# A change to a kernel

A Trainium2 kernel in raw Bass. Each change is traced through the code before it is run; then its result is given, and at the end why.

## The inputs

From the reference program:

~~~python
D_MODEL = 1024
BATCH = 1
SEQ = 512
DEPTH = 1
MEM_LEN = 256
EPS = 1e-6
CHUNK = 128
A_GROUPS = 4
A_WIDTH = D_MODEL // 2
A_HEAD = A_WIDTH // A_GROUPS
B_WIDTH = D_MODEL // 2
CONV_WIDTH = 3
POOL_WINDOWS = (2, 4, 8, 16)
C_WIDTH = D_MODEL // 2
C_GROUP = C_WIDTH // len(POOL_WINDOWS)
N_BRANCH = 3
IN_SPLITS = (2 * A_WIDTH, 2 * A_WIDTH + 3 * B_WIDTH, 2 * A_WIDTH + 3 * B_WIDTH + C_WIDTH)
IN_COLS = 2 * A_WIDTH + 3 * B_WIDTH + C_WIDTH + N_BRANCH * D_MODEL
XATTN_HEADS = 4
XATTN_HEAD_DIM = D_MODEL // XATTN_HEADS
FFN_HIDDEN = ((-(-8 * D_MODEL // 3) + 255) // 256) * 256
kernel_name = "hybrid_gated_gmlp_conv_pool_xattn_block"
_drawn_inputs = setup_inputs
def setup_inputs(seed: int = 0) -> dict:
    key = jax.random.key(seed)
    ks = jax.random.split(key, 32)
    f32 = jnp.float32
    L, D = DEPTH, D_MODEL
    def nrm(k, shape, fan_in):
        return jax.random.normal(k, shape, f32) * (fan_in ** -0.5)
    def gain(k, shape):
        return 1.0 + 0.02 * jax.random.normal(k, shape, f32)
    def small(k, shape, s=0.02):
        return s * jax.random.normal(k, shape, f32)
    return {
        "x": jax.random.normal(ks[0], (BATCH, SEQ, D), f32),
        "mem": jax.random.normal(ks[1], (BATCH, MEM_LEN, D), f32),
        "g_mix": gain(ks[2], (L, D)),
        "w_in": nrm(ks[3], (L, D, IN_COLS), D),
        "b_gate": small(ks[4], (L, N_BRANCH, D), 0.01),
        "a_ln_g": gain(ks[5], (L, A_WIDTH)),
        "a_ln_b": small(ks[6], (L, A_WIDTH)),
        "a_ws": nrm(ks[7], (L, A_GROUPS, CHUNK, CHUNK), CHUNK),
        "a_bs": gain(ks[8], (L, A_GROUPS, CHUNK)),
        "b_conv": nrm(ks[9], (L, CONV_WIDTH, B_WIDTH), CONV_WIDTH),
        "c_wg": nrm(ks[10], (L, len(POOL_WINDOWS), C_GROUP, C_GROUP), C_GROUP),
        "c_scale": gain(ks[11], (L, C_WIDTH)),
        "w_branch_a": nrm(ks[12], (L, A_WIDTH, D), A_WIDTH),
        "w_branch_b": nrm(ks[13], (L, B_WIDTH, D), B_WIDTH),
        "w_branch_c": nrm(ks[14], (L, C_WIDTH, D), C_WIDTH),
        "w_o": nrm(ks[15], (L, D, D), D),
        "g_xattn": gain(ks[16], (L, D)),
        "g_mem": gain(ks[17], (L, D)),
        "w_xq": nrm(ks[18], (L, D, D), D),
        "w_xkv": nrm(ks[19], (L, D, 2 * D), D),
        "w_xo": nrm(ks[20], (L, D, D), D),
        "g_ffn": gain(ks[21], (L, D)),
        "w_ffn_in": nrm(ks[22], (L, D, 2 * FFN_HIDDEN), D),
        "w_ffn_out": nrm(ks[23], (L, FFN_HIDDEN, D), FFN_HIDDEN),
        "g_final": gain(ks[24], (D,)),
    }
def setup_inputs(seed=0):
    import zlib
    import numpy as np
    out = dict(_drawn_inputs(seed))
    spreads = {}
    factors = {'g_mix': 2.699,
     'b_gate': 8.0,
     'a_ln_g': 8.0,
     'a_ln_b': 22.815,
     'a_bs': 8.0,
     'c_scale': 6.999,
     'g_xattn': 8.0,
     'g_mem': 8.0,
     'g_ffn': 15.335,
     'g_final': 8.145}
    for name, (base, spread) in spreads.items():
        noise = np.random.default_rng([zlib.crc32(name.encode()), seed]).standard_normal(out[name].shape)
        drawn = base * np.exp(spread * noise) if base else spread * noise
        out[name] = __import__('jax').numpy.asarray(drawn.astype(out[name].dtype))
    for name, factor in factors.items():
        out[name] = (out[name] * factor).astype(out[name].dtype)
    return out
~~~

## The kernel

This version passes the check below. Parts that the changes do not touch are left out, as marked.

~~~python
from contextlib import ExitStack
import numpy as np
import concourse.bass as bass
from concourse import mybir
F32 = mybir.dt.float32
F32R = mybir.dt.float32r
ACT = mybir.ActivationFunctionType
ALU = mybir.AluOpType
AX_X = mybir.AxisListType.X
P = 128
D = 1024
S = 512
M = 256
# ... lines 14 to 18 left out
KT = D // P
TT = S // P
MT = M // P
BT = BW // P
HT = HID // P
EPS = 1e-6
PANEL = 2048
SLOTS = 2
PAD = 16
K0 = 0
V0 = K0 + 4
# ... lines 30 to 39 left out
FI0 = XO0 + 4
FO0 = FI0 + HT
PANELS = FO0 + HT // 2
# ... lines 43 to 49 left out
def build(nc, weights, x_in, mem_in, cols_in, sgu_in, wg_in, ln_g_in, ln_b_in, gf_in, out):
    base = -(-nc.sbuf_base // 32) * 32
    def at(name, kib, shape, dt=F32):
        return nc.alloc_sbuf_tensor_at(name, [P] + shape, dt, offset=base + int(kib * 1024))
    raw = at("raw", 0, [SLOTS, PANEL])
    wh = at("wh", 16, [SLOTS, PANEL], F32R)
    wl = at("wl", 32, [SLOTS, PANEL], F32R)
    X = at("X", 48, [KT, S])
    hh = at("hh", 64, [KT, S], F32R)
    hl = at("hl", 80, [KT, S], F32R)
    kh = at("kh", 96, [KT, M], F32R)
    kl = at("kl", 104, [KT, M], F32R)
    vh = at("vh", 112, [MT, D], F32R)
    vl = at("vl", 120, [MT, D], F32R)
    acth = at("acth", 128, [3 * BT, S], F32R)
    actl = at("actl", 152, [3 * BT, S], F32R)
    merged = at("merged", 176, [KT, S])
    memr = at("memr", 176, [KT, M])
    sq = at("sq", 184, [PANEL])
    memh = at("memh", 128, [KT, M], F32R)
    meml = at("meml", 136, [KT, M], F32R)
# ... lines 71 to 80 stand in the diff
    ug = at("ug", 144, [TT, BW])
    ln_g = at("ln_g", 160, [BW])
    ln_b = at("ln_b", 162, [BW])
    wsr = at("wsr", 168, [4, CHUNK])
    wsh = at("wsh", 170, [4, CHUNK], F32R)
    wsl = at("wsl", 172, [4, CHUNK], F32R)
# ... lines 87 to 89 left out
    wgr = at("wgr", 184.5, [4, P])
# ... lines 91 to 104 left out
    rstd_q = at("rstd_q", 200, [S])
    acc2 = at("acc2", 202, [S])
    sqt = at("sqt", 192, [S])
    hidh = at("hidh", 96, [HT, S], F32R)
    hidl = at("hidl", 140, [HT, S], F32R)
    gt = at("gt", 184, [2, S])
    ut = at("ut", 188, [2, S])
    gf = at("gf", 192, [D])
    rstd_f = at("rstd_f", 196, [S])
    outb = at("outb", 48, [TT, D])
# ... lines 115 to 121 stand in the diff
    VM = 4
# ... lines 123 to 128 stand in the diff
            return ctx.enter_context(nc.semaphore(name))
        landed = [sem(f"landed{i}") for i in range(SLOTS)]
        hi_ready, lo_ready = sem("hi_ready"), sem("lo_ready")
        panel_done = sem("panel_done")
        mem_here, x_here, cols_here = sem("mem_here"), sem("x_here"), sem("cols_here")
        ln_here, ws_here, wg_here, gf_here = sem("ln_here"), sem("ws_here"), sem("wg_here"), sem("gf_here")
# ... lines 135 to 144 stand in the diff
        su_tile, su_gelu = sem("su_tile"), sem("su_gelu")
        ws_masked, wsh_ready, wsl_ready = sem("ws_masked"), sem("wsh_ready"), sem("wsl_ready")
        mixed, a_tok, a_fm = sem("mixed"), sem("a_tok"), sem("a_fm")
        acth_ready, actl_ready = sem("acth_ready"), sem("actl_ready")
        gc_even, gc_ready, xi_even, pad_ready, cx_ready, pc_even, zp_ready = (
            sem(n) for n in ("gc_even", "gc_ready", "xi_even", "pad_ready", "cx_ready", "pc_even", "zp_ready"))
        gb_even, pooled, poolh_ready, pooll_ready, pool_lin, c_scaled, wgh_ready, wgl_ready = (
            sem(n) for n in ("gb_even", "pooled", "poolh_ready", "pooll_ready", "pool_lin", "c_scaled", "wgh_ready", "wgl_ready"))
        ga_even, br_tile, merged_ready, mh_ready, ml_ready = (
# ... lines 154 to 166 stand in the diff
        block = ctx.enter_context(nc.Block())
        def col(i):
            return cols[:, i:i + 1]
        def small(i, n=1):
            return sm[:, i:i + n]
        @block.sync
        def _(sp):
            sp.dma_start(memr[:], mem_in).then_inc(mem_here, 16)
            for n in range(SLOTS):
                sp.dma_start(raw[:, n, :], weights[n]).then_inc(landed[n], 16)
            sp.dma_start(X[:], x_in).then_inc(x_here, 16)
            with sp.Fori(1, PANELS // 2) as i:
                for s in range(SLOTS):
                    sp.wait_ge(lo_ready, 2 * i + (s - 1))
                    sp.dma_start(raw[:, s, :], weights[2 * i + s]).then_inc(landed[s], 16)
            sp.wait_ge(lo_ready, PANELS - 2)
            sp.dma_start(raw[:, 0, :], weights[PANELS - 1]).then_inc(landed[0], 16)
            for t in range(TT):
                sp.wait_ge(f_out, 2 * t + 2)
                sp.dma_start(out[t * P:(t + 1) * P, :], outb[:, t, :]).then_inc(stored, 16)
            sp.wait_ge(stored, 16 * TT)
        @block.gpsimd
        def _(pool):
# ... lines 190 to 195 left out
            pool.dma_start(ln_g[:], ln_g_in.to_broadcast([P, BW])).then_inc(ln_here, 16)
            pool.dma_start(ln_b[:], ln_b_in.to_broadcast([P, BW])).then_inc(ln_here, 16)
            pool.dma_start(wsr[:], sgu_in).then_inc(ws_here, 16)
            chain(nc.gpsimd.memset(ident[:], 0.0))
            nc.gpsimd.memset(ones[:], 1.0).then_inc(const_ready, 1)
            nc.gpsimd.memset(cst[:], -0.5).then_inc(const_ready, 1)
            nc.gpsimd.affine_select(out=ident[:], in_=ident[:], compare_op=ALU.not_equal, fill=1.0, base=0,
                                    pattern=[[-1, P]], channel_multiplier=1).then_inc(const_ready, 1)
            pool.wait_ge(const_ready, 3)
            def rsqrt(dst, src, n):
                return nc.gpsimd.tensor_tensor(dst, src, cst[:].to_broadcast([P, n]), ALU.pow)
            def fold(buf, n, last):
                while n > last:
                    n //= 2
                    chain(nc.gpsimd.tensor_tensor(buf[:, 0:n], buf[:, 0:n], buf[:, n:2 * n], ALU.add))
            pool.wait_ge(mem_here, 16)
            chain(nc.gpsimd.tensor_tensor(sq[:], memr[:].rearrange("p k m -> p (k m)"),
                                          memr[:].rearrange("p k m -> p (k m)"), ALU.mult))
            fold(sq, PANEL, 2 * M)
# ... lines 215 to 220 stand in the diff
                chain(nc.gpsimd.tensor_tensor(sq[:], xv, xv, ALU.mult))
                fold(sq, PANEL, 2 * S)
                if half == 0:
                    chain(nc.gpsimd.tensor_tensor(acc_x[:], sq[:, 0:S], sq[:, S:2 * S], ALU.add))
# ... lines 225 to 235 stand in the diff
                                        pattern=[[1, CHUNK]], channel_multiplier=-1).then_inc(ws_masked, 1)
            for t in range(TT):
                pool.wait_ge(sv_var, t + 1)
                rsqrt(small(RS + t), small(VR + t), 1).then_inc(sv_rstd, 1)
            pool.wait_ge(mixed, 4)
            pool.dma_start(wgr[:], wg_in).then_inc(wg_here, 16)
            def sum_squares(ready, done):
                for k in range(KT):
                    pool.wait_ge(ready, k + 1)
                    dst = acc2 if k == 0 else sqt
                    ins = nc.gpsimd.tensor_tensor(dst[:], X[:, k, :], X[:, k, :], ALU.mult)
                    chain(ins)
                    if k:
                        ins = nc.gpsimd.tensor_tensor(acc2[:], acc2[:], sqt[:], ALU.add)
                        if k < KT - 1:
                            chain(ins)
                        else:
# ... lines 253 to 264 stand in the diff
        @block.scalar
        def _(act):
            copy = lambda o, i, **kw: nc.scalar.activation(o, i, ACT.Copy, **kw)
            def split_hi(n):
                act.wait_ge(landed[n % SLOTS], 16 * (n // SLOTS + 1))
                if n >= SLOTS:
                    act.wait_ge(panel_done, n - SLOTS + 1)
                copy(wh[:, n % SLOTS, :], raw[:, n % SLOTS, :]).then_inc(hi_ready, 1)
            act.wait_ge(mem_here, 16)
            act.wait_ge(cols_here, 16)
# ... lines 275 to 290 stand in the diff
                for mt in range(MT):
                    b = (6 if half == 0 else 4) + mt
                    if mt == 0:
                        act.wait_ge(v_even, half + 1)
                    else:
                        act.wait_ge(panel_done, V0 + 2 * half + 2)
                    copy(vh[:, mt, half * S:(half + 1) * S], bank[b][:], scale=small(RM + mt)).then_inc(vh_ready, 1)
                if half == 0:
                    split_hi(V0 + 3)
                    for k in range(KT):
                        act.wait_ge(xs_ready, k + 1)
                        copy(hh[:, k, :], xs[:, k % 4, :], scale=col(C_MIX + k)).then_inc(hh_ready, 1)
            split_hi(SV0 + 1)
            split_hi(SV0 + 2)
            for t in range(TT):
                if t < TT - 1:
                    act.wait_ge(sv_tile, t + 1)
                else:
                    act.wait_ge(panel_done, SV0 + 2)
                nc.scalar.activation(vg[:, t, :], bank[t][:], ACT.Gelu, accum_out=small(SU + t)).then_inc(sv_gelu, 1)
            act.wait_ge(ws_masked, 4)
            copy(wsh[:], wsr[:]).then_inc(wsh_ready, 1)
            split_hi(SU0 + 1)
            for t in range(TT):
                act.wait_ge(sv_centred, t + 1)
                nc.scalar.activation(svh[:, t, :], vg[:, t, :], ACT.Square, accum_out=small(SS + t)).then_inc(sv_squared, 1)
            for t in range(TT):
                act.wait_ge(sv_normed, t + 1)
                copy(svh[:, t, :], vg[:, t, :]).then_inc(svh_ready, 1)
            split_hi(SU0 + 2)
            for t in range(TT):
                if t < TT - 1:
                    act.wait_ge(su_tile, t + 1)
                else:
                    act.wait_ge(panel_done, SU0 + 2)
# ... lines 326 to 397 left out
            def exps(h):
# ... lines 399 to 401 left out
                for t in range(TT):
                    nc.scalar.activation(pr[:, h % 2, t, :], bank[4 + t // 2][:, (t % 2) * M:(t % 2 + 1) * M], ACT.Exp,
                                         bias=small(NB + t), scale=float(HD) ** -0.5,
                                         accum_out=small(SUM + t)).then_inc(exp_ready, 1)
            def pt_hi(h):
                for mt in range(MT):
                    act.wait_ge(probs_t, 2 * h + mt + 1)
                    if h >= 2:
                        act.wait_ge(heads_out, 2 * (h - 2) + 2)
                    copy(pth[:, h % 2, mt, :], bank[6 + mt][:]).then_inc(pth_ready, 1)
            def o_hi(h):
                for t in range(2):
                    act.wait_ge(heads_out, 2 * h + t + 1)
                    copy(oh[:, 2 * h + t, :], bank[6 + t][:]).then_inc(oh_ready, 1)
# ... lines 416 to 435 left out
            o_hi(3)
            for n in range(4):
                if n:
                    split_hi(XO0 + n + 1)
                for t in range(2):
# ... lines 441 to 460 stand in the diff
                if t < TT - 1:
                    act.wait_ge(fo_tile, t + 1)
                else:
                    act.wait_ge(panel_done, PANELS)
                for half in range(2):
                    nc.scalar.activation(dump[:, 2 * t + half, :], bank[(4 + 2 * t + half) % 8][:], ACT.Square,
                                         accum_out=small(FS + 2 * t + half)).then_inc(f_sq, 1)
        @block.vector
        def _(dve):
# ... lines 470 to 477 left out
            def lo(dst, v, hi):
                return V.tensor_tensor(dst, v, f32(hi), ALU.subtract)
            def lo_scaled(dst, v, scale, hi):
                return V.scalar_tensor_tensor(out=dst, in0=v, scalar=scale, in1=f32(hi), op0=ALU.mult, op1=ALU.subtract)
            def split_lo(n):
                dve.wait_ge(hi_ready, n + 1)
                lo(wl[:, n % SLOTS, :], raw[:, n % SLOTS, :], wh[:, n % SLOTS, :]).then_inc(lo_ready, 1)
            dve.wait_ge(cols_here, 16)
            for k in range(KT):
                dve.wait_ge(memh_ready, k + 1)
                lo_scaled(meml[:, k, :], memr[:, k, :], col(C_MEM + k), memh[:, k, :]).then_inc(meml_ready, 1)
# ... lines 489 to 514 stand in the diff
                    b = (6 if half == 0 else 4) + mt
                    dve.wait_ge(vh_ready, 2 * half + mt + 1)
                    cs = slice(half * S, (half + 1) * S)
# ... lines 518 to 527 stand in the diff
                                      hh[:, k - 1, :]).then_inc(hl_ready, 1)
            split_lo(SV0 + 1)
            split_lo(SV0 + 2)
            V.memset(yp[:, :, 0:4], 0.0).then_inc(pad_ready, 1)
            for t in range(TT):
                dve.wait_ge(sv_gelu, t + 1)
                chain(V.tensor_scalar(small(MU + t), small(SU + t), -1.0 / BW, None, ALU.mult))
                V.tensor_scalar(vg[:, t, :], vg[:, t, :], small(MU + t), None, ALU.add).then_inc(sv_centred, 1)
            dve.wait_ge(wsh_ready, 1)
            lo(wsl[:], wsr[:], wsh[:]).then_inc(wsl_ready, 1)
            split_lo(SU0 + 1)
            dve.wait_ge(ln_here, 32)
            for t in range(TT):
                dve.wait_ge(sv_squared, t + 1)
                V.tensor_scalar(small(VR + t), small(SS + t), 1.0 / BW, EPS, ALU.mult, ALU.add).then_inc(sv_var, 1)
            for t in range(TT):
# ... lines 544 to 547 left out
                V.tensor_tensor(vg[:, t, :], vg[:, t, :], ln_b[:], ALU.add).then_inc(sv_normed, 1)
            for t in range(TT):
                dve.wait_ge(svh_ready, t + 1)
                lo(svl[:, t, :], vg[:, t, :], svh[:, t, :]).then_inc(svl_ready, 1)
# ... lines 552 to 554 left out
            for g in range(4):
                dve.wait_ge(mixed, g + 1)
                dve.wait_ge(su_gelu, TT)
                dst = ug[:, :, g * P:(g + 1) * P]
                V.scalar_tensor_tensor(out=dst, in0=bank[4 + g][:].rearrange("p (c d) -> p c d", c=TT),
                                       scalar=col(C_BS + g), in1=dst, op0=ALU.add, op1=ALU.mult).then_inc(a_tok, 1)
            V.memset(zp[:, :, 0:PAD], 0.0).then_inc(pad_ready, 1)
            for n in range(2):
                split_lo(XI0 + n + 1)
                for t in range(2):
                    i = 2 * n + t
                    y, c = yp[:, i % 2, :], cv[:, i, :]
                    dve.wait_ge(xi_even if t == 0 else panel_done, n + 1 if t == 0 else XI0 + n + 1)
# ... lines 568 to 580 left out
            def pool_window(g):
# ... lines 582 to 585 left out
                for lvl in range(g + 1):
                    sh, first = 1 << lvl, (2 << lvl) - 1
                    dst = (wa, wb)[lvl % 2]
# ... lines 589 to 631 left out
            for b in range(3):
                for half in range(2):
# ... lines 634 to 637 left out
                    for t in range(4):
# ... lines 639 to 645 left out
                        dst = merged[:, i, :] if b == 0 else sig[:, t, :]
# ... lines 647 to 654 left out
            def residual_lo(i, gain, first):
                dve.wait_ge(hh_ready, first + i + 1)
                lo_scaled(hl[:, i, :], X[:, i, :], col(gain + i), hh[:, i, :]).then_inc(hl_ready, 1)
            for n in range(4):
                split_lo(WO0 + n + 1)
                for t in range(2):
                    i = 2 * n + t
                    dve.wait_ge(wo_even if t == 0 else panel_done, n + 1 if t == 0 else WO0 + n + 1)
                    V.tensor_tensor(X[:, i, :], bank[2 * (n % 2) + t][:], X[:, i, :], ALU.add).then_inc(x2_ready, 1)
                    residual_lo(i, C_X, KT)
            def q_lo(h):
                for t in range(2):
                    b = 2 * (h % 2) + t
                    dve.wait_ge(q_even if t == 0 else panel_done, h + 1 if t == 0 else Q0 + h + 1)
                    V.tensor_tensor(bank[b][:], bank[b][:], rstd_q[:], ALU.mult).then_inc(q_scaled, 1)
                for t in range(2):
                    dve.wait_ge(qh_ready, 2 * h + t + 1)
                    lo(ql[:, h % 2, t, :], bank[2 * (h % 2) + t][:], qh[:, h % 2, t, :]).then_inc(ql_ready, 1)
            def softmax(h):
# ... lines 674 to 677 left out
                V.tensor_scalar(small(NB, TT), small(MX, TT), -float(HD) ** -0.5, None, ALU.mult).then_inc(max_ready, 1)
                dve.wait_ge(exp_ready, TT * (h + 1))
                chain(V.reciprocal(small(REC, TT), small(SUM, TT)))
                for t in range(TT):
                    V.tensor_scalar(pr[:, h % 2, t, :], pr[:, h % 2, t, :], small(REC + t), None, ALU.mult).then_inc(probs, 1)
            def pt_lo(h):
                for mt in range(MT):
                    dve.wait_ge(pth_ready, 2 * h + mt + 1)
                    lo(ptl[:, h % 2, mt, :], bank[6 + mt][:], pth[:, h % 2, mt, :]).then_inc(ptl_ready, 1)
            def o_lo(h):
                for t in range(2):
                    dve.wait_ge(oh_ready, 2 * h + t + 1)
# ... lines 690 to 697 stand in the diff
            softmax(0)
            split_lo(Q0 + 3)
            q_lo(2)
            pt_lo(0)
            softmax(1)
            o_lo(0)
            split_lo(Q0 + 4)
# ... lines 705 to 714 left out
            for n in range(4):
                if n:
                    split_lo(XO0 + n + 1)
                for t in range(2):
                    i = 2 * n + t
                    dve.wait_ge(xo_even if t == 0 else panel_done, n + 1 if t == 0 else XO0 + n + 1)
# ... lines 721 to 737 stand in the diff
                    dve.wait_ge(u_scaled, it * 2 + (t + 1))
                    dve.wait_ge(silu_ready, it * 2 + (t + 1))
# ... lines 740 to 746 stand in the diff
                dve.wait_ge(f_sq, 2 * t + 2)
                chain(V.tensor_tensor(small(FV + t), small(FS + 2 * t), small(FS + 2 * t + 1), ALU.add))
                V.tensor_scalar(small(FV + t), small(FV + t), 1.0 / D, EPS, ALU.mult, ALU.add).then_inc(f_var, 1)
                dve.wait_ge(f_rstd, t + 1)
                for half in range(2):
                    cs = slice(half * S, (half + 1) * S)
                    V.scalar_tensor_tensor(out=outb[:, t, cs], in0=bank[(4 + 2 * t + half) % 8][:], scalar=small(FR + t),
                                           in1=gf[:, cs], op0=ALU.mult, op1=ALU.mult).then_inc(f_out, 1)
        @block.tensor
        def _(pe):
# ... lines 757 to 760 left out
            def fm_tile(dst, slot, t, rh, rl, ks=range(KT), first=0, ready=None, free=None):
                for k in ks:
                    if ready:
                        pe.wait_ge(ready[0], ready[1] + k + 1)
                    c = slice(k * 256 + t * P, k * 256 + (t + 1) * P)
                    ins = mm3(dst, wh[:, slot, c], wl[:, slot, c], rh(k), rl(k), k == 0, k == KT - 1)
                return ins
            def fm_panel(n, rh, rl, even, free, ready=None, width=S):
                pe.wait_ge(lo_ready, n + 1)
                for t in range(2):
                    if free:
                        pe.wait_ge(*free[t])
                    ins = fm_tile(bank[2 * (n % 2) + t][:, 0:width], n % SLOTS, t, rh, rl, ready=ready)
                    ins.then_inc(even if t == 0 else panel_done, 1)
            def tm_pair(n, banks, lhs, even, before=None):
                for half in range(2):
                    pe.wait_ge(lo_ready, n + half + 1)
                    for t, b in enumerate(banks):
                        if half == 0 and before:
                            before(t)
                        for k in range(4):
                            c = slice(k * S, (k + 1) * S)
                            slot = (n + half) % SLOTS
                            ins = mm3(bank[b][:], *lhs(4 * half + k, t), wh[:, slot, c], wl[:, slot, c],
                                      half == 0 and k == 0, half == 1 and k == 3)
                        if t == len(banks) - 1:
# ... lines 787 to 816 stand in the diff
                fm_panel(GC0 + n, h_hi, h_lo, gc_even, [(sv_gelu, 2 * n + t + 1) for t in range(2)])
            pe.wait_ge(svl_ready, TT)
            pe.wait_ge(wsl_ready, 1)
            for g in range(4):
                pe.wait_ge(su_gelu, g + 1)
                c = slice(g * P, (g + 1) * P)
# ... lines 823 to 841 left out
            def gate_panel(b, half, j):
                slot = (3 * half + j) % 2
                pe.wait_ge(lo_ready, b * 6 + (GA0 + 3 * half + j + 1))
                for t in range(2):
                    pe.wait_ge(low_read, b * 8 + (4 * half + 2 * j + t + 1))
                    ins = fm_tile(bank[2 * j + t][:], slot, t, h_hi, h_lo)
                    ins.then_inc(ga_even if t == 0 else panel_done, 1)
            def branch_panel(b, half):
                slot = (3 * half + 2) % 2
                pe.wait_ge(lo_ready, b * 6 + (GA0 + 3 * half + 3))
                for t in range(4):
# ... lines 853 to 860 left out
                    ins.then_inc(br_tile if t < 3 else panel_done, 1)
# ... lines 862 to 866 left out
            for n in range(4):
                fm_panel(WO0 + n, lambda k: mh[:, k, :], lambda k: ml[:, k, :], wo_even,
                         [(low_read, 4 + 20 + 2 * n + t + 1) if n < 2 else (x2_ready, 2 * (n - 2) + t + 1) for t in range(2)],
                         ready=(ml_ready, 0))
            def q_panel(h):
                n = Q0 + h
                pe.wait_ge(lo_ready, n + 1)
                for t in range(2):
                    pe.wait_ge(*((x2_ready, 2 * (h + 2) + t + 1) if h < 2 else (ql_ready, 2 * (h - 2) + t + 1)))
                    ins = fm_tile(bank[2 * (h % 2) + t][:], n % SLOTS, t, h_hi, h_lo, ready=(hl_ready, KT))
                    ins.then_inc(q_even if t == 0 else panel_done, 1)
# ... lines 878 to 888 stand in the diff
                for t in range(TT):
                    dst = bank[4 + t // 2][:, (t % 2) * M:(t % 2 + 1) * M]
                    for d in range(2):
                        c = slice(t * P, (t + 1) * P)
                        ins = mm3(dst, qh[:, h % 2, d, c], ql[:, h % 2, d, c], kh[:, 2 * h + d, :], kl[:, 2 * h + d, :],
# ... lines 894 to 913 left out
            def out_part(n, ks, done=False):
                pe.wait_ge(lo_ready, XO0 + n + 1)
                for t in range(2):
                    if ks[0] == 0:
                        pe.wait_ge(*((ql_ready, 2 * (n + 2) + t + 1) if n < 2 else (x3_ready, 2 * (n - 2) + t + 1)))
                    ins = fm_tile(bank[2 * (n % 2) + t][:], (XO0 + n) % SLOTS, t, lambda k: oh[:, k, :],
                                  lambda k: ol[:, k, :], ks=ks, ready=(ol_ready, 0))
                    if done:
                        ins.then_inc(xo_even if t == 0 else panel_done, 1)
# ... lines 923 to 946 left out
            def ffn_in(it, first):
                for j in range(2):
                    n = FI0 + j
                    pe.wait_ge(lo_ready, it * 2 + (n + 1))
                    for t in range(2):
                        if first:
                            pe.wait_ge(x3_ready, 4 + 2 * j + t + 1)
                        else:
                            pe.wait_ge(g_scaled if j == 0 else u_scaled, it * 2 + (t - 1))
                        ins = fm_tile(bank[2 * j + t][:], n % SLOTS, t, h_hi, h_lo, ready=(hl_ready, 2 * KT) if first else None)
                        ins.then_inc((gate_even if j == 0 else up_even) if t == 0 else panel_done, 1)
# ... lines 958 to 964 stand in the diff
            for n in range(HT // 2):
                pe.wait_ge(lo_ready, FO0 + n + 1)
                pe.wait_ge(hidl_ready, 2 * n + 2)
                slot = (FO0 + n) % SLOTS
                for t in range(TT):
                    for half in range(2):
# ... lines 971 to 977 stand in the diff
                            elif b < 4:
                                pe.wait_ge(u_scaled, HT)
                        if n == HT // 2 - 2:
                            for k in range(4):
                                nc.tensor.matmul(bank[b][:, k * P:(k + 1) * P], X[:, 4 * half + k, t * P:(t + 1) * P], ident[:],
                                                 start=False, stop=False, skip_group_check=True)
                        for k in range(2):
                            c = slice(k * D + half * S, k * D + (half + 1) * S)
                            r = slice(t * P, (t + 1) * P)
                            ins = mm3(bank[b][:], hidh[:, 2 * n + k, r], hidl[:, 2 * n + k, r], wh[:, slot, c], wl[:, slot, c],
                                      n == 0 and k == 0, n == HT // 2 - 1 and k == 1)
                    if t == TT - 1:
                        ins.then_inc(panel_done, 1)
# ... lines 991 to 1039 left out
~~~

## The check

Each version is built for the chip and then run in the instruction-level simulator with its race detector on. The run must end, and the outputs must be finite and agree with the reference within bounds. A version can fail by a data race, a semaphore race, a deadlock, NaN or inf, wrong values, a read of memory that it has not written, or a refusal by the build. The simulator fills memory that was never written with NaN and refuses most reads of bytes that still belong to an earlier tile.

## Change 1, to the kernel above

~~~diff
--- before.py
+++ after.py
@@ -71,10 +71,7 @@
     xs = at("xs", 184, [4, S])
     acc_m = at("acc_m", 192, [M])
     acc_x = at("acc_x", 194, [S])
-    var_m = at("var_m", 196, [M])
-    var_x = at("var_x", 198, [S])
-    rstd_x = at("rstd_x", 200, [S])
-    rstd_m = at("rstd_m", 202, [M])
+    rstd_m = at("rstd_m", 200, [2 * M])
     vg = at("vg", 192, [TT, BW])
     svh = at("svh", 176, [TT, BW], F32R)
     svl = at("svl", 184, [TT, BW], F32R)
@@ -115,7 +112,7 @@
     ones = at("ones", 204.25, [P])
     ident = at("ident", 204.75, [P])
     cols = at("cols", 205.25, [COLS])
-    sm = at("sm", 205.875, [64])
+    sm = at("sm", 205.875, [96])
     cst = at("cst", 206.25, [1])
     hd = at("hd", 206.5, [PAD])
     RM = 0
@@ -123,6 +120,7 @@
     SU, SS, MU, VR, RS = 8, 12, 16, 20, 24
     MX, NB, SUM, REC = 28, 32, 36, 40
     FS, FV, FR = 44, 52, 56
+    XV, XR, QV, QR, GV, GR = 60, 64, 68, 72, 76, 80
     with ExitStack() as ctx:
         bank = [ctx.enter_context(nc.psum_tensor(f"bank{i}", [P, S], F32)) for i in range(8)]
         def sem(name):
@@ -135,10 +133,12 @@
         const_ready = sem("const_ready")
         pool_step, dve_step, act_step = sem("pool_step"), sem("dve_step"), sem("act_step")
         memh_ready, meml_ready = sem("memh_ready"), sem("meml_ready")
-        acc_m_ready, sums_m, var_m_ready, rstd_m_ready = sem("acc_m_ready"), sem("sums_m"), sem("var_m_ready"), sem("rstd_m_ready")
-        acc_x_ready, sums_x, var_x_ready, rstd_x_ready = sem("acc_x_ready"), sem("sums_x"), sem("var_x_ready"), sem("rstd_x_ready")
+        acc_m_ready, sums_m, var_m_ready, rstd_m_ready, spread_m, spread_m_read = (
+            sem(n) for n in ("acc_m_ready", "sums_m", "var_m_ready", "rstd_m_ready", "spread_m", "spread_m_read"))
+        acc_x_ready, sums_x, var_x_ready, rstd_x_ready, spread_x = (
+            sem(n) for n in ("acc_x_ready", "sums_x", "var_x_ready", "rstd_x_ready", "spread_x"))
         xs_ready, hh_ready, hl_ready = sem("xs_ready"), sem("hh_ready"), sem("hl_ready")
-        k_even, k_scaled, kh_ready, kl_ready = sem("k_even"), sem("k_scaled"), sem("kh_ready"), sem("kl_ready")
+        k_scaled, kh_ready, kl_ready = sem("k_scaled"), sem("kh_ready"), sem("kl_ready")
         v_even, vh_ready, vl_ready = sem("v_even"), sem("vh_ready"), sem("vl_ready")
         sv_tile, sv_gelu, sv_centred, sv_squared, sv_var, sv_rstd, sv_normed, svh_ready, svl_ready = (
             sem(n) for n in ("sv_tile", "sv_gelu", "sv_centred", "sv_squared", "sv_var", "sv_rstd", "sv_normed", "svh_ready", "svl_ready"))
@@ -154,13 +154,13 @@
             sem(n) for n in ("ga_even", "br_tile", "merged_ready", "mh_ready", "ml_ready"))
         low_read = sem("low_read")
         high_read = sem("high_read")
-        wo_even, x2_ready, acc_2, sums_2, var_2, rstd_2 = (
-            sem(n) for n in ("wo_even", "x2_ready", "acc_2", "sums_2", "var_2", "rstd_2"))
+        wo_even, x2_ready, acc_2, sums_2, var_2, rstd_2, spread_2, spread_2_read = (
+            sem(n) for n in ("wo_even", "x2_ready", "acc_2", "sums_2", "var_2", "rstd_2", "spread_2", "spread_2_read"))
         q_even, q_scaled, qh_ready, ql_ready = (sem(n) for n in ("q_even", "q_scaled", "qh_ready", "ql_ready"))
         scores, max_ready, exp_ready, probs, probs_t, pth_ready, ptl_ready, heads_out, oh_ready, ol_ready = (
             sem(n) for n in ("scores", "max_ready", "exp_ready", "probs", "probs_t", "pth_ready", "ptl_ready", "heads_out", "oh_ready", "ol_ready"))
-        xo_even, x3_ready, acc_3, sums_3, var_3, rstd_3 = (
-            sem(n) for n in ("xo_even", "x3_ready", "acc_3", "sums_3", "var_3", "rstd_3"))
+        xo_even, x3_ready, acc_3, sums_3, var_3, rstd_3, spread_3, spread_3_read = (
+            sem(n) for n in ("xo_even", "x3_ready", "acc_3", "sums_3", "var_3", "rstd_3", "spread_3", "spread_3_read"))
         gate_even, up_even, g_scaled, u_scaled, silu_ready, u_prod, hidh_ready, hidl_ready = (
             sem(n) for n in ("gate_even", "up_even", "g_scaled", "u_scaled", "silu_ready", "u_prod", "hidh_ready", "hidl_ready"))
         fo_tile, f_sq, f_var, f_rstd, f_out, stored = (sem(n) for n in ("fo_tile", "f_sq", "f_var", "f_rstd", "f_out", "stored"))
@@ -215,6 +215,8 @@
             chain(nc.gpsimd.tensor_tensor(acc_m[:], sq[:, 0:M], sq[:, M:2 * M], ALU.add))
             nc.gpsimd.tensor_copy(acc_m[:], acc_m[:]).then_inc(acc_m_ready, 1)
             pool.wait_ge(acc_m_ready, 1)
+            pool.wait_ge(var_m_ready, 1)
+            rsqrt(small(RM, MT), small(VM, MT), MT).then_inc(rstd_m_ready, 1)
             pool.wait_ge(x_here, 16)
             for half in range(2):
                 xv = X[:, 4 * half:4 * half + 4, :].rearrange("p k s -> p (k s)")
@@ -225,11 +227,8 @@
                 else:
                     chain(nc.gpsimd.tensor_tensor(sq[:, 0:S], sq[:, 0:S], sq[:, S:2 * S], ALU.add))
                     nc.gpsimd.tensor_tensor(acc_x[:], acc_x[:], sq[:, 0:S], ALU.add).then_inc(acc_x_ready, 1)
-            pool.wait_ge(var_m_ready, 2)
-            rsqrt(rstd_m[:], var_m[:], M).then_inc(rstd_m_ready, 1)
-            rsqrt(small(RM, MT), small(VM, MT), MT).then_inc(rstd_m_ready, 1)
             pool.wait_ge(var_x_ready, 1)
-            rsqrt(rstd_x[:], var_x[:], S).then_inc(rstd_x_ready, 1)
+            rsqrt(small(XR, TT), small(XV, TT), TT).then_inc(rstd_x_ready, 1)
             pool.wait_ge(ws_here, 16)
             for g in range(4):
                 nc.gpsimd.affine_select(out=wsr[:, g, :], in_=wsr[:, g, :], compare_op=ALU.is_ge, fill=0.0, base=0,
@@ -253,12 +252,12 @@
                             ins.then_inc(done, 1)
             sum_squares(x2_ready, acc_2)
             pool.wait_ge(var_2, 1)
-            rsqrt(rstd_q[:], rstd_q[:], S).then_inc(rstd_2, 1)
+            rsqrt(small(QR, TT), small(QV, TT), TT).then_inc(rstd_2, 1)
             sum_squares(x3_ready, acc_3)
             pool.wait_ge(acc_3, 1)
             pool.dma_start(gf[:], gf_in.to_broadcast([P, D])).then_inc(gf_here, 16)
             pool.wait_ge(var_3, 1)
-            rsqrt(rstd_f[:], rstd_f[:], S).then_inc(rstd_3, 1)
+            rsqrt(small(GR, TT), small(GV, TT), TT).then_inc(rstd_3, 1)
             for t in range(TT):
                 pool.wait_ge(f_var, t + 1)
                 rsqrt(small(FR + t), small(FV + t), 1).then_inc(f_rstd, 1)
@@ -275,16 +274,16 @@
             for k in range(KT):
                 copy(memh[:, k, :], memr[:, k, :], scale=col(C_MEM + k)).then_inc(memh_ready, 1)
             split_hi(0)
+            split_hi(K0 + 1)
+            split_hi(K0 + 2)
             for n in range(4):
-                split_hi(K0 + n + 1)
-                for t in range(2):
-                    i = 2 * n + t
-                    act.wait_ge(k_scaled, i + 1)
-                    copy(kh[:, i, :], bank[2 * (n % 2) + t][:, 0:M]).then_inc(kh_ready, 1)
-            act.wait_ge(rstd_m_ready, 2)
+                if n:
+                    split_hi(K0 + n + 2)
+                act.wait_ge(k_scaled, n + 1)
+                copy(kh[:, 2 * n:2 * n + 2, :], bank[n][:].rearrange("p (t m) -> p t m", t=2)).then_inc(kh_ready, 1)
+            act.wait_ge(rstd_m_ready, 1)
             for half in range(2):
                 if half == 0:
-                    split_hi(V0 + 1)
                     split_hi(V0 + 2)
                 else:
                     split_hi(V0 + 4)
@@ -441,20 +440,21 @@
                     i = 2 * n + t
                     act.wait_ge(x3_ready, i + 1)
                     copy(hh[:, i, :], X[:, i, :], scale=col(C_FFN + i)).then_inc(hh_ready, 1)
+            split_hi(FI0 + 1)
             with act.Fori(0, HT // 2) as it:
-                for s in range(2):
-                    slot = (s + 1) % 2
-                    act.wait_ge(landed[slot], it * 16 + 16 * ((FI0 + 1 + s) // 2 + 1))
-                    act.wait_ge(panel_done, it * 2 + (FI0 + s))
-                    copy(wh[:, slot, :], raw[:, slot, :]).then_inc(hi_ready, 1)
-                    if s == 0:
-                        for t in range(2):
-                            act.wait_ge(g_scaled, it * 2 + (t + 1))
-                            nc.scalar.activation(gt[:, t, :], gt[:, t, :], ACT.Silu).then_inc(silu_ready, 1)
+                for t in range(2):
+                    act.wait_ge(g_scaled, it * 2 + (t + 1))
+                    nc.scalar.activation(gt[:, t, :], gt[:, t, :], ACT.Silu).then_inc(silu_ready, 1)
+                act.wait_ge(landed[0], it * 16 + 16 * ((FI0 + 2) // SLOTS + 1))
+                act.wait_ge(panel_done, it * 2 + (FI0 + 1))
+                copy(wh[:, 0, :], raw[:, 0, :]).then_inc(hi_ready, 1)
                 for t in range(2):
                     act.wait_ge(u_prod, it * 2 + (t + 1))
                     copy(hidh[:, it * 2 + t, :], ut[:, t, :]).then_inc(hidh_ready, 1)
-            for n in range(FO0 + 1, PANELS):
+                act.wait_ge(landed[1], it * 16 + 16 * ((FI0 + 3) // SLOTS + 1))
+                act.wait_ge(panel_done, it * 2 + (FI0 + 2))
+                copy(wh[:, 1, :], raw[:, 1, :]).then_inc(hi_ready, 1)
+            for n in range(FO0 + 2, PANELS):
                 split_hi(n)
             dump = raw[:].rearrange("p s (q c) -> p (s q) c", c=S)
             for t in range(TT):
@@ -489,26 +489,24 @@
             split_lo(0)
             split_lo(1)
             dve.wait_ge(sums_m, 1)
-            V.tensor_scalar(var_m[:], bank[4][:, 0:M], 1.0 / D, EPS, ALU.mult, ALU.add).then_inc(var_m_ready, 1)
-            V.tensor_scalar(small(VM, MT), bank[4][:, M:M + MT], 1.0 / D, EPS, ALU.mult, ALU.add).then_inc(var_m_ready, 1)
-            dve.wait_ge(rstd_m_ready, 1)
+            V.tensor_scalar(small(VM, MT), bank[4][:, 0:MT], 1.0 / D, EPS, ALU.mult, ALU.add).then_inc(var_m_ready, 1)
+            split_lo(K0 + 2)
+            dve.wait_ge(spread_m, 1)
+            V.tensor_copy(rstd_m[:], bank[4][:]).then_inc(spread_m_read, 1)
+            dve.wait_ge(spread_m_read, 1)
             for n in range(4):
                 if n:
-                    split_lo(K0 + n + 1)
-                for t in range(2):
-                    i, b = 2 * n + t, bank[2 * (n % 2) + t]
-                    dve.wait_ge(k_even if t == 0 else panel_done, n + 1)
-                    V.tensor_tensor(b[:, 0:M], b[:, 0:M], rstd_m[:], ALU.mult).then_inc(k_scaled, 1)
-                for t in range(2):
-                    i, b = 2 * n + t, 2 * (n % 2) + t
-                    dve.wait_ge(kh_ready, i + 1)
-                    lo(kl[:, i, :], bank[b][:, 0:M], kh[:, i, :]).then_inc(kl_ready, 1)
+                    split_lo(K0 + n + 2)
+                dve.wait_ge(panel_done, K0 + n + 1)
+                V.tensor_tensor(bank[n][:], bank[n][:], rstd_m[:], ALU.mult).then_inc(k_scaled, 1)
+                dve.wait_ge(kh_ready, n + 1)
+                lo(kl[:, 2 * n:2 * n + 2, :], bank[n][:].rearrange("p (t m) -> p t m", t=2),
+                   kh[:, 2 * n:2 * n + 2, :]).then_inc(kl_ready, 1)
             for half in range(2):
                 if half == 0:
-                    split_lo(V0 + 1)
                     split_lo(V0 + 2)
                     dve.wait_ge(sums_x, 1)
-                    V.tensor_scalar(var_x[:], bank[0][:], 1.0 / D, EPS, ALU.mult, ALU.add).then_inc(var_x_ready, 1)
+                    V.tensor_scalar(small(XV, TT), bank[0][:, 0:TT], 1.0 / D, EPS, ALU.mult, ALU.add).then_inc(var_x_ready, 1)
                 else:
                     split_lo(V0 + 4)
                 for mt in range(MT):
@@ -518,10 +516,10 @@
                     lo_scaled(vl[:, mt, cs], bank[b][:], small(RM + mt), vh[:, mt, cs]).then_inc(vl_ready, 1)
                 if half == 0:
                     split_lo(V0 + 3)
-                    dve.wait_ge(rstd_x_ready, 1)
+                    dve.wait_ge(spread_x, 1)
                     for k in range(KT + 1):
                         if k < KT:
-                            V.tensor_tensor(xs[:, k % 4, :], X[:, k, :], rstd_x[:], ALU.mult).then_inc(xs_ready, 1)
+                            V.tensor_tensor(xs[:, k % 4, :], X[:, k, :], bank[0][:], ALU.mult).then_inc(xs_ready, 1)
                         if k:
                             dve.wait_ge(hh_ready, k)
                             lo_scaled(hl[:, k - 1, :], xs[:, (k - 1) % 4, :], col(C_MIX + k - 1),
@@ -690,8 +688,10 @@
                     lo(ol[:, 2 * h + t, :], bank[6 + t][:], oh[:, 2 * h + t, :]).then_inc(ol_ready, 1)
             split_lo(Q0 + 1)
             dve.wait_ge(sums_2, 1)
-            V.tensor_scalar(rstd_q[:], bank[4][:], 1.0 / D, EPS, ALU.mult, ALU.add).then_inc(var_2, 1)
-            dve.wait_ge(rstd_2, 1)
+            V.tensor_scalar(small(QV, TT), bank[4][:, 0:TT], 1.0 / D, EPS, ALU.mult, ALU.add).then_inc(var_2, 1)
+            dve.wait_ge(spread_2, 1)
+            V.tensor_copy(rstd_q[:], bank[4][:]).then_inc(spread_2_read, 1)
+            dve.wait_ge(spread_2_read, 1)
             q_lo(0)
             split_lo(Q0 + 2)
             q_lo(1)
@@ -721,17 +721,17 @@
                     V.tensor_tensor(X[:, i, :], bank[2 * (n % 2) + t][:], X[:, i, :], ALU.add).then_inc(x3_ready, 1)
                     residual_lo(i, C_FFN, 2 * KT)
             dve.wait_ge(sums_3, 1)
-            V.tensor_scalar(rstd_f[:], bank[4][:], 1.0 / D, EPS, ALU.mult, ALU.add).then_inc(var_3, 1)
+            V.tensor_scalar(small(GV, TT), bank[4][:, 0:TT], 1.0 / D, EPS, ALU.mult, ALU.add).then_inc(var_3, 1)
+            split_lo(FI0 + 1)
+            dve.wait_ge(spread_3, 1)
+            V.tensor_copy(rstd_f[:], bank[4][:]).then_inc(spread_3_read, 1)
+            dve.wait_ge(spread_3_read, 1)
             with dve.Fori(0, HT // 2) as it:
-                for s in range(2):
-                    slot = (s + 1) % 2
-                    dve.wait_ge(hi_ready, it * 2 + (FI0 + 2 + s))
-                    lo(wl[:, slot, :], raw[:, slot, :], wh[:, slot, :]).then_inc(lo_ready, 1)
-                    if s == 0:
-                        dve.wait_ge(rstd_3, 1)
-                        for t in range(2):
-                            dve.wait_ge(gate_even if t == 0 else panel_done, it * 1 + 1 if t == 0 else it * 2 + (FI0 + 1))
-                            V.tensor_tensor(gt[:, t, :], bank[t][:], rstd_f[:], ALU.mult).then_inc(g_scaled, 1)
+                for t in range(2):
+                    dve.wait_ge(gate_even if t == 0 else panel_done, it * 1 + 1 if t == 0 else it * 2 + (FI0 + 1))
+                    V.tensor_tensor(gt[:, t, :], bank[t][:], rstd_f[:], ALU.mult).then_inc(g_scaled, 1)
+                dve.wait_ge(hi_ready, it * 2 + (FI0 + 3))
+                lo(wl[:, 0, :], raw[:, 0, :], wh[:, 0, :]).then_inc(lo_ready, 1)
                 for t in range(2):
                     dve.wait_ge(up_even if t == 0 else panel_done, it * 1 + 1 if t == 0 else it * 2 + (FI0 + 2))
                     V.tensor_tensor(ut[:, t, :], bank[2 + t][:], rstd_f[:], ALU.mult).then_inc(u_scaled, 1)
@@ -740,7 +740,9 @@
                     V.tensor_tensor(ut[:, t, :], ut[:, t, :], gt[:, t, :], ALU.mult).then_inc(u_prod, 1)
                     dve.wait_ge(hidh_ready, it * 2 + (t + 1))
                     lo(hidl[:, it * 2 + t, :], ut[:, t, :], hidh[:, it * 2 + t, :]).then_inc(hidl_ready, 1)
-            for n in range(FO0 + 1, PANELS):
+                dve.wait_ge(hi_ready, it * 2 + (FI0 + 4))
+                lo(wl[:, 1, :], raw[:, 1, :], wh[:, 1, :]).then_inc(lo_ready, 1)
+            for n in range(FO0 + 2, PANELS):
                 split_lo(n)
             dve.wait_ge(gf_here, 16)
             for t in range(TT):
@@ -787,30 +789,46 @@
                             ins.then_inc(panel_done, 1)
                         elif half == 1:
                             ins.then_inc(even, 1)
+            def sum_columns(dst, acc, tiles):
+                for t in range(tiles):
+                    ins = nc.tensor.matmul(dst[:, t:t + 1], acc[:, t * P:(t + 1) * P], ones[:, 0:1], start=True, stop=True)
+                return ins
+            def spread(dst, first, tiles):
+                for t in range(tiles):
+                    ins = nc.tensor.matmul(dst[:, t * P:(t + 1) * P], small(first + t).to_broadcast([P, P]), ident[:],
+                                           start=True, stop=True)
+                return ins
             h_hi, h_lo = (lambda k: hh[:, k, :]), (lambda k: hl[:, k, :])
             for n in range(4):
-                fm_panel(K0 + n, lambda k: memh[:, k, :], lambda k: meml[:, k, :], k_even,
-                         [(kl_ready, 2 * (n - 2) + t + 1) for t in range(2)] if n >= 2 else None,
-                         ready=(meml_ready, 0), width=M)
+                pe.wait_ge(lo_ready, K0 + n + 1)
+                for t in range(2):
+                    ins = fm_tile(bank[n][:, t * M:(t + 1) * M], (K0 + n) % SLOTS, t, lambda k: memh[:, k, :],
+                                  lambda k: meml[:, k, :], ready=(meml_ready, 0))
+                ins.then_inc(panel_done, 1)
                 if n == 0:
                     pe.wait_ge(acc_m_ready, 1)
                     pe.wait_ge(const_ready, 3)
-                    nc.tensor.matmul(bank[4][:, 0:M], ones[:], acc_m[:], start=True, stop=True)
-                    for mt in range(MT):
-                        ins = nc.tensor.matmul(bank[4][:, M + mt:M + mt + 1], acc_m[:, mt * P:(mt + 1) * P], ones[:, 0:1],
-                                               start=True, stop=True)
-                    ins.then_inc(sums_m, 1)
+                    sum_columns(bank[4], acc_m, MT).then_inc(sums_m, 1)
+                if n == 1:
+                    pe.wait_ge(rstd_m_ready, 1)
+                    spread(bank[4][:, 0:M], RM, MT)
+                    spread(bank[4][:, M:2 * M], RM, MT).then_inc(spread_m, 1)
             def mem_pair(k, t):
                 return memh[:, k, t * P:(t + 1) * P], meml[:, k, t * P:(t + 1) * P]
             tm_pair(V0, (6, 7), mem_pair, v_even)
             pe.wait_ge(acc_x_ready, 1)
-            pe.wait_ge(kl_ready, 2 * KT // 2)
-            nc.tensor.matmul(bank[0][:], ones[:], acc_x[:], start=True, stop=True).then_inc(sums_x, 1)
-            tm_pair(V0 + 2, (4, 5), mem_pair, v_even, before=lambda t: pe.wait_ge(var_m_ready, 2))
+            pe.wait_ge(kl_ready, 4)
+            sum_columns(bank[0], acc_x, TT).then_inc(sums_x, 1)
+            def spread_rstd_x(t):
+                if t == 0:
+                    pe.wait_ge(spread_m_read, 1)
+                if t == 1:
+                    pe.wait_ge(rstd_x_ready, 1)
+                    spread(bank[0], XR, TT).then_inc(spread_x, 1)
+            tm_pair(V0 + 2, (4, 5), mem_pair, v_even, before=spread_rstd_x)
             def h_pair(k, t):
                 return hh[:, k, t * P:(t + 1) * P], hl[:, k, t * P:(t + 1) * P]
             pe.wait_ge(hl_ready, KT)
-            pe.wait_ge(var_x_ready, 1)
             tm_pair(SV0, (0, 1, 2, 3), h_pair, sv_tile)
             tm_pair(SU0, (4, 5, 6, 7), h_pair, su_tile, before=lambda t: pe.wait_ge(vl_ready, 4))
             for n in range(2):
@@ -878,11 +896,14 @@
                     if h == 0 and t == 0:
                         pe.wait_ge(acc_2, 1)
                         pe.wait_ge(high_read, 4 + 20 + 1)
-                        nc.tensor.matmul(bank[4][:], ones[:], acc2[:], start=True, stop=True).then_inc(sums_2, 1)
+                        sum_columns(bank[4], acc2, TT).then_inc(sums_2, 1)
+                    if h == 0 and t == 1:
+                        pe.wait_ge(rstd_2, 1)
+                        spread(bank[4], QR, TT).then_inc(spread_2, 1)
             def score(h):
                 pe.wait_ge(ql_ready, 2 * h + 2)
                 if h == 0:
-                    pe.wait_ge(var_2, 1)
+                    pe.wait_ge(spread_2_read, 1)
                     pe.wait_ge(high_read, 4 + 20 + 2)
                 else:
                     pe.wait_ge(exp_ready, TT * h)
@@ -958,7 +979,10 @@
                         if first and j == 0 and t == 0:
                             pe.wait_ge(acc_3, 1)
                             pe.wait_ge(exp_ready, TT * HEADS)
-                            nc.tensor.matmul(bank[4][:], ones[:], acc2[:], start=True, stop=True).then_inc(sums_3, 1)
+                            sum_columns(bank[4], acc2, TT).then_inc(sums_3, 1)
+                        if first and j == 0 and t == 1:
+                            pe.wait_ge(rstd_3, 1)
+                            spread(bank[4], GR, TT).then_inc(spread_3, 1)
             ffn_in(0, True)
             with pe.Fori(1, HT // 2) as it:
                 ffn_in(it, False)
@@ -971,7 +995,7 @@
                         b = (4 + 2 * t + half) % 8
                         if n == 0:
                             if b == 4:
-                                pe.wait_ge(var_3, 1)
+                                pe.wait_ge(spread_3_read, 1)
                                 pe.wait_ge(ol_ready, 2 * HEADS)
                             elif b < 2:
                                 pe.wait_ge(g_scaled, HT)
~~~

### Trace

1. The diff, hunk by hunk.
- Layout: `var_m`, `var_x`, `rstd_x` go; `rstd_m` is 512 floats at 200 KiB.
- `sm` grows from 64 to 96 floats; six column names are added, from `XV` 60 to `GR` 80.
- Semaphores: `spread_m`, `spread_m_read`, `spread_x` and a pair each for 2 and 3; `k_even` goes.
- Pool: the `RM` rsqrt moves before `x_here`; the other three work on `sm` columns.
- ACT: K panels copied whole from `bank[n]`; the panel split order shifts; FFN loop reordered.
- DVE: variances on columns, copies from bank 4, `xs` multiplies by `bank[0][:]`, FFN loop reordered.
- PE: K panels in banks 0 to 3; `sum_columns` and `spread` in banks 4 and 0; new waits in `q_panel`, `score`, `ffn_in` and the output stage.

2. Space. `sm` holds 96*4 = 384 B = 0.375 KiB, so 205.875 + 0.375 = 206.25, exactly where `cst` starts. The highest column is `GR` + 3 = 83, below 96; `FR` ends at 59. `rstd_m` takes 2 KiB, 200 to 202. `acc_x` ends at 196 and `sq` at 192. The later `vg` ends at 200. No printed overlap is live.

3. Arithmetic of the helpers. `sum_columns` multiplies `acc[:, t*P:(t+1)*P]` transposed by `ones[:, 0:1]`, giving one token's total per partition in column t. `spread` has lhsT[k, i] = small[k] and rhs the identity, so out[i, j] = small[j] on every partition i: token t*128 + j in column t*128 + j. Both operands are F32 in SBUF and the output is 128 columns of one bank. The values are right. For memory, two spreads of 256 fill all 512 columns, matching two K tiles side by side.

4. Can the repeated `start=True` within one bank destroy sums? The Trainium skill's page "PSUM — Partial Sum Buffer" says the flag clears bits over the bank, not data. Each column or block is a finished one-matmul group. In K panels, tile t = 0 finishes its eight k steps before t = 1 starts. Nothing later accumulates onto the cleared part, so no sum is lost.

5. K phase start. DVE does `split_lo(0)`, `split_lo(1)`, then `sums_m`. ACT supplies `hi_ready` 2 with no panel wait. PE panel 0 needs `lo_ready` 1, then `acc_m_ready`, and raises `sums_m`. DVE writes VM and raises `var_m_ready` to 1. Pool, now waiting before `x_here`, writes RM and raises `rstd_m_ready` to 1. PE finishes panel 1 (`lo_ready` 2), waits for that and spreads. DVE's `split_lo(2)` needs `hi_ready` 3, from ACT's `split_hi(2)` after `panel_done` 1. No cycle.

6. K loop. n = 0: DVE waits `panel_done` 1, scales bank 0, `k_scaled` 1; ACT copies, `kh_ready` 1; DVE subtracts, `kl_ready` 1. n = 1: ACT `split_hi(3)` needs `panel_done` 2, which PE gives without further DVE work. n = 2: panel 4 needs `panel_done` 3; PE panel 2 needs `lo_ready` 3, present since before the spread wait. n = 3: `split_hi(5)` needs `panel_done` 4; PE panel 3 needs `lo_ready` 4, from `split_lo(3)` at n = 1. The splits run 0 to 5, then `V0 + 2` = 6: none skipped or repeated.

7. Does anything share bank 4 unordered? The VM read precedes the spread through `var_m_ready`, Pool, `rstd_m_ready`. The DVE copy waits `spread_m`; the V matmuls into bank 4 wait `spread_m_read` in `before(0)`. DVE also waits on `spread_m_read` before it reads `rstd_m`, so the same-engine read is covered. K data occupy one bank per panel, and PE is on a later bank while DVE works.

8. Bank 0 for x. PE waits `kl_ready` 4, now four increments in all, after both readers of banks 0 to 3. `sum_columns` raises `sums_x`; DVE, past `split_lo(6)`, writes XV; Pool writes XR. PE enters panel 6 with `lo_ready` 7, does bank 4, then `before(1)` waits `rstd_x_ready` and spreads to bank 0. DVE meanwhile needs `vh_ready` 1 and 2 from banks 6 and 7, already produced, and `split_lo(7)` needs `panel_done` 6, also present. So `spread_x` arrives. An open group in bank 4 is not touched by writes to bank 0.

9. Who could overwrite bank 0 while `xs` reads it? `SV0` waits `hl_ready` 8. That follows `hh_ready` 8, which follows `xs_ready` 8, so all eight reads are complete. The dropped `var_x_ready` wait is implied. `xs` overlays `sq`, whose last Pool read precedes `acc_x_ready` and hence `spread_x`. Each multiply has one PSUM input only.

10. RM readers. ACT waits `rstd_m_ready` 1; the old second increment no longer exists. DVE reads RM only after `vh_ready`. Closed.

11. Query phase. `q_panel(0)`: tile 0, then `acc_2`, `high_read` 25, columns, `sums_2`; tile 1; then `rstd_2` and the spread. DVE is at `sums_2` after `split_lo(Q0 + 1)`, whose ACT half needs `panel_done` no higher than Q0. It raises `var_2`, Pool gives `rstd_2`. `score(0)` waits `spread_2_read` before overwriting bank 4. Pool rewrites `acc2` only after `var_2`, hence after PE's read. This closes.

12. FFN entry. `sums_3` after tile 0; DVE writes GV, `var_3`; `split_lo(FI0 + 1)` needs `panel_done` FI0, met. Pool gives `rstd_3`, PE spreads after tile 1, DVE copies and waits `spread_3_read`. Bank 4 is next written in the output stage behind `spread_3_read`.

13. FFN loop. HID is 2816, so HT = 22 and 11 trips. FI0 is even, as the old `slot = (s + 1) % 2` for panel `FI0 + 1` shows. Trip 0 handles FI0+2 in slot 0 (`panel_done` FI0+1, `hi_ready` FI0+3) and FI0+3 in slot 1 (FI0+2, FI0+4). Trip 5 handles FI0+12 and FI0+13. Trip 10 handles FI0+22 = FO0 and FO0+1; the tail starts at FO0+2. `landed` targets are FI0/2 + 2 units of 16 for both slots on trip 0, correct.

14. Could the new order lock? PE's up panel on trip 0 has `lo_ready` FI0+2 from before the loop. Trip 1's gate needs FI0+3, which DVE produces after the gate scaling; its up panel needs FI0+4, produced after `hidl`. ACT's silu comes first and needs only `g_scaled`; its slot 0 copy needs the gate panel that DVE already saw. `gt` is rewritten after `hidh_ready`, which follows `u_prod`, the last reader. `ut` is rewritten after the same ACT read. No loop of waits appears.

15. Weighing. Lines left out may hold further users of `kl_ready` or of 200 KiB; the printed lines show no further user of `kl_ready`, and at 200 KiB only `rstd_q`, which is written later, in the query phase. The riskiest new access is the long DVE read of `bank[0][:]` between PE phases, closed by `pe.wait_ge(hl_ready, KT)`. Every traced place closes, so the forecast is a pass.

Verdict before the run: it passes the check (chance of passing: 90 in 100).

### Result

The version passed the check.

## Why change 1 passed

A near version deadlocked:

~~~text
DeadlockException: Deadlock detected!
simulate(): machine quiescent with 17 timeline(s) still parked — deadlock:
  core 0 I-1815: parked on SemWait { wait: SyncWait { sync_type: semaphore, id: 103, ant_name: Some("lo_ready"), wait_mode: sem_ge_imm, wait_value: Some(3), wait_reg: None }, receive_overhead_ns: 12 }
  core 0 I-198: parked on SemWait { wait: SyncWait { sync_type: semaphore, id: 126, ant_name: Some("var_x_ready"), wait_mode: sem_ge_imm, wait_value: Some(1), wait_reg: None }, receive_overhead_ns: 35 }
[cut]
~~~

From that version to this one:

~~~diff
--- before.py
+++ after.py
@@ -275,6 +275,9 @@
                 copy(memh[:, k, :], memr[:, k, :], scale=col(C_MEM + k)).then_inc(memh_ready, 1)
             split_hi(0)
+            split_hi(K0 + 1)
+            split_hi(K0 + 2)
             for n in range(4):
-                split_hi(K0 + n + 1)
+                if n:
+                    split_hi(K0 + n + 2)
                 act.wait_ge(k_scaled, n + 1)
                 copy(kh[:, 2 * n:2 * n + 2, :], bank[n][:].rearrange("p (t m) -> p t m", t=2)).then_inc(kh_ready, 1)
@@ -282,5 +285,4 @@
             for half in range(2):
                 if half == 0:
-                    split_hi(V0 + 1)
                     split_hi(V0 + 2)
                 else:
@@ -494,6 +496,6 @@
             dve.wait_ge(spread_m_read, 1)
             for n in range(4):
-                if n > 1:
-                    split_lo(K0 + n + 1)
+                if n:
+                    split_lo(K0 + n + 2)
                 dve.wait_ge(panel_done, K0 + n + 1)
                 V.tensor_tensor(bank[n][:], bank[n][:], rstd_m[:], ALU.mult).then_inc(k_scaled, 1)
@@ -503,5 +505,4 @@
             for half in range(2):
                 if half == 0:
-                    split_lo(V0 + 1)
                     split_lo(V0 + 2)
                     dve.wait_ge(sums_x, 1)
~~~

The easiest place to break is the start of the K phase. DVE now runs `split_lo(K0 + 2)` before its K loop, so it needs `hi_ready` 3 before it can produce the first `k_scaled`.

ACT's added `split_hi(K0 + 1)` and `split_hi(K0 + 2)`, both before `act.wait_ge(k_scaled, n + 1)`, supply that count. `split_hi(2)` waits for `landed[0]` 32, whose load SP issues after `lo_ready` 1, and for `panel_done` 1. PE raises that after panel 0, which needs `lo_ready` 1 and no K scaling.

In the near version ACT ran `split_hi(K0 + n + 1)` inside the loop. On trip 0 it reached `hi_ready` 2 and then waited for `k_scaled` 1. DVE stood before that scaling, in `split_lo(2)`, waiting for `hi_ready` 3. This is a cycle between ACT and DVE.

The message shows two parked waits that follow from it. One is `lo_ready` 3, likely PE at panel K0+2. The other is `var_x_ready` 1, Pool's wait, which needs DVE to go on. The printed part does not show the ACT and DVE waits themselves; they follow from the code.

Since `K0 + n + 2` now brings in panel 5 at n = 3, `split_hi(V0 + 1)` goes, and each panel is still split once. The deciding rule comes from the code: each engine's stream waits in order, and no increment may stand behind a wait that depends on it.

On a chip. No chip run of this version is shown, and a pass in the simulator leaves that open.

The trace in hindsight. Step 5 decided it: it took `hi_ready` 3 back to `split_hi(2)` and `panel_done` 1, with no `k_scaled` in between. Step 6 carried this through panels 3 to 6. Step 15 named the `bank[0][:]` read as the riskiest access; the near run shows that the K prefetch order was a real weak spot, though step 5 had closed it. Steps 11 and 12 rested partly on left-out ACT and PE lines around the query and output phases. The pass settles for the simulator the doubts about the `sm` columns, bank 4, bank 0 and the reordered FFN loop.

To carry over. When one engine's panel split is moved ahead of a loop, check that the engine feeding it also issues the matching split before its first wait on that loop's results, and that each panel is still split once.
